# A change to a kernel

A Trainium2 kernel in raw Bass for eight cores. Each change is traced through the code before it is run; then its result is given, and at the end why.

## The inputs

From the reference program:

~~~python
D_MODEL = 1024
BATCH = 1
SEQ = 1024
DEPTH = 1
CHUNK = 64
LEFT_CHUNKS = 8
BAND_CHUNKS = LEFT_CHUNKS + 1
BAND = BAND_CHUNKS * CHUNK
MAX_REL = 128
N_REL = (CHUNK - 1) + MAX_REL + 1
CONV_WIDTH = D_MODEL // 2
CONV_KERNEL = 31
ATT_HEADS = 8
ATT_HEAD_DIM = 64
ATT_WIDTH = ATT_HEADS * ATT_HEAD_DIM
MEM_LEN = 256
MEM_HEADS = 4
MEM_HEAD_DIM = 128
MEM_WIDTH = MEM_HEADS * MEM_HEAD_DIM
N_BRANCHES = 3
D_FF = 2816
EPS = 1e-6
MASK_VALUE = -1e30
COL_CONV = 2 * CONV_WIDTH
COL_ATT = 3 * ATT_WIDTH
COL_MEM = MEM_WIDTH
COL_GATE = N_BRANCHES * D_MODEL
IN_COLS = COL_CONV + COL_ATT + COL_MEM + COL_GATE
kernel_name = "chunk_causal_hybrid_conformer_block"
_drawn_inputs = setup_inputs
def setup_inputs(seed: int = 0) -> dict:
    key = jax.random.key(seed)
    ks = jax.random.split(key, 24)
    L = DEPTH
    def nrm(k, shape, scale):
        return jax.random.normal(k, shape, jnp.float32) * scale
    def gain(k, shape):
        return 1.0 + nrm(k, shape, 0.05)
    return {
        "x": nrm(ks[0], (BATCH, SEQ, D_MODEL), 1.0),
        "mem": nrm(ks[1], (BATCH, MEM_LEN, D_MODEL), 1.0),
        "ffn1_norm": gain(ks[2], (L, D_MODEL)),
        "ffn1_w_up": nrm(ks[3], (L, D_MODEL, 2 * D_FF), D_MODEL ** -0.5),
        "ffn1_w_down": nrm(ks[4], (L, D_FF, D_MODEL), D_FF ** -0.5),
        "mix_norm": gain(ks[5], (L, D_MODEL)),
        "mem_norm": gain(ks[6], (L, D_MODEL)),
        "w_in": nrm(ks[7], (L, D_MODEL, IN_COLS), D_MODEL ** -0.5),
        "b_gate": nrm(ks[8], (L, N_BRANCHES * D_MODEL), 0.1),
        "conv_dw_w": nrm(ks[9], (L, CONV_KERNEL, CONV_WIDTH), CONV_KERNEL ** -0.5),
        "conv_dw_b": nrm(ks[10], (L, CONV_WIDTH), 0.02),
        "conv_ln_g": gain(ks[11], (L, CONV_WIDTH)),
        "conv_ln_b": nrm(ks[12], (L, CONV_WIDTH), 0.02),
        "conv_w_pw": nrm(ks[13], (L, CONV_WIDTH, D_MODEL), CONV_WIDTH ** -0.5),
        "att_rel_bias": nrm(ks[14], (L, ATT_HEADS, N_REL), 0.5),
        "att_w_o": nrm(ks[15], (L, ATT_WIDTH, D_MODEL), ATT_WIDTH ** -0.5),
        "mem_w_kv": nrm(ks[16], (L, D_MODEL, 2 * MEM_WIDTH), D_MODEL ** -0.5),
        "mem_w_o": nrm(ks[17], (L, MEM_WIDTH, D_MODEL), MEM_WIDTH ** -0.5),
        "w_out": nrm(ks[18], (L, D_MODEL, D_MODEL), D_MODEL ** -0.5),
        "ffn2_norm": gain(ks[19], (L, D_MODEL)),
        "ffn2_w_up": nrm(ks[20], (L, D_MODEL, 2 * D_FF), D_MODEL ** -0.5),
        "ffn2_w_down": nrm(ks[21], (L, D_FF, D_MODEL), D_FF ** -0.5),
        "final_norm": gain(ks[22], (D_MODEL,)),
    }
def setup_inputs(seed=0):
    import zlib
    import numpy as np
    out = dict(_drawn_inputs(seed))
    spreads = {}
    factors = {'mix_norm': 2.825,
     'mem_norm': 8.0,
     'b_gate': 4.669,
     'conv_dw_b': 15.666,
     'conv_ln_g': 10.698,
     'conv_ln_b': 29.339,
     'ffn2_norm': 3.012}
    for name, (base, spread) in spreads.items():
        noise = np.random.default_rng([zlib.crc32(name.encode()), seed]).standard_normal(out[name].shape)
        drawn = base * np.exp(spread * noise) if base else spread * noise
        out[name] = __import__('jax').numpy.asarray(drawn.astype(out[name].dtype))
    for name, factor in factors.items():
        out[name] = (out[name] * factor).astype(out[name].dtype)
    return out
~~~

## The kernel

This version passes the check below. Parts that the changes do not touch are left out, as marked.

~~~python
from contextlib import ExitStack
import concourse.bass as bass
from concourse import mybir
F32 = mybir.dt.float32
F32R = mybir.dt.float32r
ALU = mybir.AluOpType
ACT = mybir.ActivationFunctionType
AX = mybir.AxisListType
CORES = 8
P = 128
SEQ = 1024
OWN = SEQ // CORES
# ... lines 13 to 21 left out
CONV = 512
CT = CONV // P
# ... lines 24 to 26 left out
HEADS = 8
DH = 64
PAIRS = HEADS // 2
# ... lines 30 to 32 left out
MH = 4
# ... lines 34 to 36 left out
BANK = 512
# ... lines 38 to 44 left out
U_MV = U_MK + MH
U_CONV = U_MV + 4
U_Q = U_CONV + 2 * CT
U_MQ = U_Q + 4
U_K = U_MQ + 4
U_V = U_K + 4
U_GATE = U_V + 4
U_MIX = U_GATE + 24
U_OUT = U_MIX + 12
U_FFN2 = U_OUT + 8
UNITS = U_FFN2 + 6 * GROUPS
RAW = 8
CUT = 4
# ... lines 58 to 63 left out
WEIGHT_SUMS = (((1, 0), "add", (1, 1)), ((1, 1),), ((0, 0), "add", (0, 1)), ((0, 0),),
               ((0, 0), "add", (1, 1)), ((1, 0), "subtract", (0, 0)), ((0, 1), "subtract", (1, 1)))
ROW_SUMS = (((0, 0),), ((1, 0), "subtract", (0, 0)), ((1, 1),), ((0, 1), "subtract", (1, 1)),
# ... lines 67 to 90 left out
C_DWB = C_DW + CT * TAPS
C_LNG = C_DWB + CT
C_LNB = C_LNG + CT
N_PAR = C_LNB + CT
MEM_AT = tuple(range(2, 2 + KT))
MEM_ITEMS = MH // 2
ITEMS = MEM_ITEMS + HEADS
CONV_BRANCH, ATT_BRANCH, MEM_BRANCH = 0, 1, 2
MIX = tuple((b, c) for c in range(2) for b in (CONV_BRANCH, MEM_BRANCH, ATT_BRANCH))
GATE_BANK = (1, 2, 0, 1, 2, 0)
MIX_BANK = (1, 2, 0, 3, 4, 5)
# ... lines 102 to 119 left out
def lo_on_vector(u):
    return u >= U_Q
def raw_slot(u):
    if u < U_WIDE:
        return u % RAW, u - RAW if u >= RAW else None
    i = (u - U_WIDE) % (2 * RAW)
    return (RAW + i if i < RAW else (U_WIDE + i) % RAW), u - 2 * RAW if u >= U_WIDE + RAW else None
# ... lines 127 to 136 stand in the diff
    return (n, 0) if n < MEM_ITEMS else (MEM_ITEMS + (n - MEM_ITEMS) // 2, (n - MEM_ITEMS) % 2)
def ends_product(n):
    return n < MEM_ITEMS or (n - MEM_ITEMS) % 2 == 1
def program(nc, a, y_out):
    bias_rows = nc.dram_tensor("bias_rows", (HEADS, P, LOC), F32, kind="Internal").ap()
    with ExitStack() as ctx:
        def sem(name):
            return ctx.enter_context(nc.semaphore(name))
# ... lines 145 to 182 left out
        into = raw_region()
        into("f_raw", [P, F_RAW, UNIT])
        mem_tok = into("mem_tok", [P, MT, D])
        hi_region, lo_region = region(size([P, CUT, UNIT])), region(size([P, CUT, UNIT]))
        w_hi = hi_region()("w_hi", [P, CUT, UNIT], F32R)
        w_lo = lo_region()("w_lo", [P, CUT, UNIT], F32R)
        into = hi_region()
        f_hi, sums_a = into("f_hi", [P, F_CUT, PIECE], F32R), into("sums_a", [P, SUMS // 2, PIECE])
        into = lo_region()
# ... lines 192 to 195 left out
        mv_1 = fixed("mv_1", [P, BANK])
        h_region = region(2 * size([P, STRASSEN, KT // 2, HN]))
        into = h_region()
        s_hi = into("s_hi", [P, STRASSEN, KT // 2, HN], F32R)
        s_lo = into("s_lo", [P, STRASSEN, KT // 2, HN], F32R)
        into = h_region()
# ... lines 202 to 205 left out
        mk = into("mk", [P, MH, MEM])
        mv = (into("mv_0", [P, BANK]), mv_1)
        w_wide = h_region()("w_wide", [P, 2 * KT, LOC])
        x_region = region(size([P, KT, LOC]))
        into = x_region()
        x = into("x", [P, KT, LOC])
        into = x_region()
        q_tok, mq_tok = into("q_tok", [P, BANK]), into("mq_tok", [P, BANK])
        conv_in = into("conv_in", [P, CT, CROWS])
        qt, mqt = into("qt", [P, PAIRS, P]), into("mqt", [P, MH, P])
# ... lines 216 to 225 stand in the diff
        hid_hi, hid_lo, hid_whole = [], [], []
        for par in range(2):
            into = hid_regions[par]()
            hid_hi.append(into(f"hid_hi{par}", [P, 2, LOC], F32R))
            hid_lo.append(into(f"hid_lo{par}", [P, 2, LOC], F32R))
            into = hid_regions[par]()
            into(f"hid_beside{par}", [P, 2, LOC])
# ... lines 233 to 236 left out
        vals = hid_regions[0]()("vals", [P, LT, BANK])
        keys = hid_regions[1]()("keys", [P, PAIRS, LOC])
        into = hid_regions[1]()
        yt_hi, yt_lo = into("yt_hi", [P, KT, P], F32R), into("yt_lo", [P, KT, P], F32R)
        into = hid_regions[0]()
        y, y_part, h2 = into("y", [P, D]), into("y_part", [P, BANK]), into("h2", [P, D])
        junk = hid_regions[0]()("junk", [P, D])
        act_region = region(4 * size([P, LOC]))
        into = act_region()
        up_gate, up_value = into("up_gate", [P, 2, LOC]), into("up_value", [P, 2, LOC])
        into = act_region()
        sq_sum, std, rstd = into("sq_sum", [P, LOC]), into("std", [P, LOC]), into("rstd", [P, LOC])
        into = act_region()
        squared = [into(f"squared{i}", [P, KT // 2, HN]) for i in range(2)]
        diagonal = act_region()("diagonal", [P, LOC])
        into = act_region()
        bias, probs = into("bias", [P, 2, LOC]), into("probs", [P, 2, LOC])
        into = act_region()
        h2t_hi, h2t_lo = into("h2t_hi", [P, KT, P], F32R), into("h2t_lo", [P, KT, P], F32R)
        silu2 = into("silu2", [P, 2, 2 * P])
        memt_region = region(2 * size([P, KT, MEM]))
        into = memt_region()
        mem_hi, mem_lo = into("mem_hi", [P, KT, MEM], F32R), into("mem_lo", [P, KT, MEM], F32R)
        mem_sq = memt_region()("mem_sq", [P, MT, D])
# ... lines 261 to 267 stand in the diff
        hid2t_lo = into("hid2t_lo", [P, 2, 2, P], F32R)
        out = into("out", [P, D])
        ps = ctx.enter_context(nc.psum_tensor("ps", [P, 8 * BANK], F32))
        ps_banks = ps[:].rearrange("p (b c) -> p b c", b=8)
        def bank(b):
            return ps[:, b * BANK:(b + 1) * BANK]
        def halves(b):
            return ps_banks[:, b:b + 2, 0:HN]
        def split(t):
            return t.rearrange("p (i c) -> p i c", i=2)
        w_loaded = [sem(f"w_loaded{i}") for i in range(2 * RAW)]
        w_hi_done, w_lo_pool, w_lo_dve, w_used = sem("w_hi_done"), sem("w_lo_pool"), sem("w_lo_dve"), sem("w_used")
        const_ready, ident_ready, params_loaded = sem("const_ready"), sem("ident_ready"), sem("params_loaded")
        gain_loaded, direct_done, direct_out = sem("gain_loaded"), sem("direct_done"), sem("direct_out")
        x_loaded = {(k, r): sem(f"x_loaded{k}{r}") for k in range(2) for r in range(2)}
        f_sum_done, f_hi_done, f_lo_done, f_used = sem("f_sum_done"), sem("f_hi_done"), sem("f_lo_done"), sem("f_used")
        gained_done = {(k, r): sem(f"gained_done{k}{r}") for k in range(2) for r in range(2)}
        squared_done, squared_added = sem("squared_done"), sem("squared_added")
        gate_scaled, value_scaled = sem("gate_scaled"), sem("value_scaled")
        row_sum_done, s_hi_done, s_lo_pool, s_lo_dve = (
            sem("row_sum_done"), sem("s_hi_done"), sem("s_lo_pool"), sem("s_lo_dve"))
        mem_loaded, gates_loaded, mask_loaded, gains_loaded = (
            sem("mem_loaded"), sem("gates_loaded"), sem("mask_loaded"), sem("gains_loaded"))
        bias_loaded = [sem("bias_loaded0"), sem("bias_loaded1")]
        rows_stored, y_stored = sem("rows_stored"), sem("y_stored")
        sq_done, sum_done, total_done, std_done = sem("sq_done"), sem("sum_done"), sem("total_done"), sem("std_done")
        row_rcp_done, spread_done, rstd_spread = sem("row_rcp_done"), sem("spread_done"), sem("rstd_spread")
        rstd_done, scaled_done, h_hi_done, h_lo_done = (
            sem("rstd_done"), sem("scaled_done"), sem("h_hi_done"), sem("h_lo_done"))
        first_done, add_done = sem("first_done"), sem("add_done")
        silu_done, prod_done, hid_hi_done, hid_lo_done = (
            sem("silu_done"), sem("prod_done"), sem("hid_hi_done"), sem("hid_lo_done"))
        hid_lo_first = sem("hid_lo_first")
        down_done, acc_done = sem("down_done"), sem("acc_done")
        mem_sq_done, mem_std_done, mem_rstd_done, mem_scaled = (
            sem("mem_sq_done"), sem("mem_std_done"), sem("mem_rstd_done"), sem("mem_scaled"))
        mem_hi_done, mem_lo_done = sem("mem_hi_done"), sem("mem_lo_done")
        mk_out, mv_out, k_out, v_out = sem("mk_out"), sem("mv_out"), sem("k_out"), sem("v_out")
        x_turned, x_tok_done = sem("x_turned"), sem("x_tok_done")
        glu_sig_done, conv_in_done, tap_done, conv_turned = (
            sem("glu_sig_done"), sem("conv_in_done"), sem("tap_done"), sem("conv_turned"))
        ln_sum_done, ln_mean_done, ln_sq_done, ln_std_done = (
# ... lines 310 to 320 stand in the diff
        res_done, res_sq_done, res_sum_done, res_std_done, res_rstd_done = (
            sem("res_done"), sem("res_sq_done"), sem("res_sum_done"), sem("res_std_done"), sem("res_rstd_done"))
        h2_done, h2_turned, h2t_hi_done, h2t_lo_done = (
            sem("h2_done"), sem("h2_turned"), sem("h2t_hi_done"), sem("h2t_lo_done"))
        silu2_done, prod2_done, hid2_turned, hid2t_hi_done, hid2t_lo_done = (
            sem("silu2_done"), sem("prod2_done"), sem("hid2_turned"), sem("hid2t_hi_done"), sem("hid2t_lo_done"))
        gained_out, out_done, out_done_act = sem("gained_out"), sem("out_done"), sem("out_done_act")
        def in_two(t):
            return t.rearrange("p (i c) -> p i c", i=2)
        def raw(u):
            i = raw_slot(u)[0]
            return in_two(w_raw[:, i, :]) if i < RAW else w_wide[:, 2 * (i - RAW):2 * (i - RAW) + 2, 0:PIECE]
        def lo_wait(engine, u):
            engine.wait_ge(w_lo_dve if lo_on_vector(u) else w_lo_pool, lo_count(u))
        def cut_lo(engine, ops, u, done):
            engine.wait_ge(w_hi_done, sum(map(is_cut, range(u + 1))))
            ops.tensor_tensor(in_two(w_lo[:, u % CUT, :]), raw(u), in_two(w_hi[:, u % CUT, :].bitcast(F32)),
                              ALU.subtract).then_inc(done, 1)
# ... lines 339 to 343 left out
        def f_raw_wait(engine, f):
            engine.wait_ge(w_loaded[f % F_RAW], 16 * (f // F_RAW + 1))
# ... lines 346 to 374 left out
        def cut_rows(ops, engine, m, chunk, done):
            engine.wait_ge(s_hi_done, 2 * ROW_ORDER.index(m) + chunk + 1)
            s = slice(2 * chunk, 2 * chunk + 2)
            ops.tensor_tensor(s_lo[:, m, s, :], whole_rows(m, chunk), s_hi[:, m, s, :].bitcast(F32),
                              ALU.subtract).then_inc(done, 1)
        def cut_piece(pool, p):
            pool.wait_ge(f_hi_done, p + 1)
            nc.gpsimd.tensor_tensor(f_lo[:, f_slot(p), :], whole_piece(p)[0], f_hi[:, f_slot(p), :].bitcast(F32),
                                    ALU.subtract).then_inc(f_lo_done, 1)
        def hidden(g, t):
            return hid_whole[g % 2][:, t, :]
        def hidden_lo(ops, engine, g, t, done):
            engine.wait_ge(hid_hi_done, 2 * g + (1 - t) + 1)
            ops.tensor_tensor(hid_lo[g % 2][:, t, :], hidden(g, t), hid_hi[g % 2][:, t, :].bitcast(F32),
                              ALU.subtract).then_inc(done, 1)
        block = ctx.enter_context(nc.Block())
        @block.sync
        def _(sp):
            def load_rows(k, r):
                cols = slice(r * HN, (r + 1) * HN)
                tiles = slice(k * KT // 2, (k + 1) * KT // 2)
# ... lines 396 to 411 left out
            for f in range(F_UNITS):
# ... lines 413 to 416 left out
                sp.dma_start(w_raw[:, f % F_RAW, :], a["weights"][f]).then_inc(w_loaded[f % F_RAW], 16)
            for u in range(UNITS):
                if U_WIDE <= u < U_MIX + 2 * RAW:
                    sp.wait_ge(w_used, U_GATE + (u - U_WIDE) * 3 // 4)
                slot, before = raw_slot(u)
                if before is not None and is_cut(before):
                    lo_wait(sp, before)
# ... lines 424 to 429 left out
                sp.dma_start(raw(u), in_two(a["weights"][F_UNITS + u])).then_inc(w_loaded[slot], 16)
            sp.wait_ge(out_done, 1)
            sp.dma_start(y_out[:, 0:BANK], out[:, 0:BANK]).then_inc(y_stored, 16)
# ... lines 433 to 465 left out
        def _(pe):
            def step(dst, stationary, moving, start, stop):
                (sh, sl), (mh, ml) = stationary, moving
                nc.tensor.matmul(dst, sh, mh, start=start, stop=False)
                nc.tensor.matmul(dst, sh, ml, start=False, stop=False)
                return nc.tensor.matmul(dst, sl, mh, start=False, stop=stop)
            def both(hi, lo, *at):
                return hi[at], lo[at]
            ALL = slice(None)
            def weight(u, at_col, width):
                s = (ALL, u % CUT, slice(at_col, at_col + width))
                return both(w_hi, w_lo, *s)
            def rows(k, half):
                return both(h_hi, h_lo, ALL, k, slice(half * HN, (half + 1) * HN))
# ... lines 480 to 487 left out
            def spread_factors():
                pe.wait_ge(spread_done, 1)
                for r in range(LT):
                    to = 6 * BANK + r * P
# ... lines 492 to 514 left out
            def up(g, j):
# ... lines 516 to 525 left out
                for k in range(KT // 2):
                    if g == 1 and k % 2 == 0:
                        row_lo_wait(pe, m, k // 2)
                    mm = step(bank(j % 4)[:, 0:HN], both(f_hi, f_lo, ALL, f_slot(p), slice(k * P, (k + 1) * P)),
                              both(s_hi, s_lo, ALL, m, k), k == 0, k == KT // 2 - 1)
# ... lines 531 to 534 left out
            def down(g, d):
# ... lines 536 to 557 left out
                for k in range(2):
                    slot = f_slot(piece_down(g, d // 4, k))
                    for half in range(2):
                        a_hid = both(hid_hi[g % 2], hid_lo[g % 2], ALL, k, slice(half * HN, (half + 1) * HN))
                        mm = step(pair((d + 2) % 4, half),
                                  both(f_hi, f_lo, ALL, slot, slice(d % 4 * P, (d % 4 + 1) * P)),
# ... lines 564 to 580 left out
            for t in range(MH):
                u = U_MK + t
                lo_wait(pe, u)
                pe.wait_ge(acc_done, KT * (GROUPS - 1) + 6 + t // 2 + 1)
                for k in range(KT):
                    mm = step(bank(t)[:, 0:MEM], weight(u, k * P, P), both(mem_hi, mem_lo, ALL, k), k == 0, k == KT - 1)
# ... lines 587 to 590 left out
            for j in range(4):
                u = U_MV + j
                lo_wait(pe, u)
                for i in range(2):
                    k = 2 * j + i
                    for m in range(MT):
                        mm = step(bank(6 + m), both(mem_hi, mem_lo, ALL, k, slice(m * P, (m + 1) * P)),
                                  weight(u, i * BANK, BANK), k == 0, k == KT - 1)
                mm.then_inc(w_used, 1)
            for t in range(CT):
                pe.wait_ge(mk_out, t + 1)
                for i in range(2):
                    u = U_CONV + 2 * t + i
                    pe.wait_ge(w_loaded[raw_slot(u)[0]], 16 * raw_count(u))
                    for k in range(KT):
                        if t == 0 and i == 0:
                            pe.wait_ge(scaled_done, k + 1)
                        mm = nc.tensor.matmul(bank(t)[:, i * GATE_AT:i * GATE_AT + CROWS],
                                              w_raw[:, raw_slot(u)[0], k * P:(k + 1) * P], scaled[1][:, k, HN - CROWS:HN],
# ... lines 610 to 618 left out
            def own(k):
                return both(h_hi, h_lo, ALL, k, slice(BACK, LOC))
            def project(b, u, j):
                lo_wait(pe, u)
                for i in range(2):
                    k = 2 * j + i
                    mm = step(bank(b), own(k), weight(u, i * BANK, BANK), k == 0, k == KT - 1)
# ... lines 626 to 632 left out
            for j in range(4):
                project(4, U_Q + j, j)
# ... lines 635 to 638 left out
            for t in range(PAIRS):
                u = U_K + t
                lo_wait(pe, u)
# ... lines 642 to 645 left out
                for k in range(KT):
                    for half in range(2):
                        mm = step(pair(t % 2, half), weight(u, k * P, P), rows(k, half), k == 0, k == KT - 1)
# ... lines 649 to 652 left out
            for j in range(4):
                u = U_V + j
                lo_wait(pe, u)
                for i in range(2):
                    k = 2 * j + i
                    for r in range(LT):
                        if k == 0 and r == LT - 1:
                            pe.wait_ge(k_out, 3)
                        mm = step(bank(V_BANK[r]), both(h_hi, h_lo, ALL, k, slice(r * P, (r + 1) * P)),
                                  weight(u, i * BANK, BANK), k == 0, k == KT - 1)
                mm.then_inc(w_used, 1)
                if j == 0:
                    pe.wait_ge(tap_done, CT * TAPS)
                    for t in range(CT):
                        mm = nc.tensor.transpose(bank(1)[:, t * P:(t + 1) * P], conv[:, t, :], ident[:])
                    mm.then_inc(conv_turned, 1)
                if j == 2:
                    pe.wait_ge(ln_done, 1)
                    pe.wait_ge(k_out, PAIRS)
                    for t in range(CT):
# ... lines 673 to 675 left out
            def gate(n):
                p, j = n // 4, n % 4
                if j == 0:
                    if p == 1:
                        pe.wait_ge(ct_done, CT)
# ... lines 681 to 687 left out
            def scores(n):
                if n == 0:
                    pe.wait_ge(v_out, 1)
                elif n <= MEM_ITEMS:
# ... lines 692 to 694 left out
                if n < MEM_ITEMS:
# ... lines 696 to 699 left out
                else:
                    h = n - MEM_ITEMS
                    r, t = slice(DH * (h % 2), DH * (h % 2 + 1)), h // 2
# ... lines 703 to 706 left out
            def turn_probs(n):
# ... lines 708 to 712 left out
                for i in range(2 * MT if n < MEM_ITEMS else LT):
                    to = 5 * BANK + i * P
                    mm = nc.tensor.transpose(ps[:, to:to + P], probs[:, n % 2, i * P:(i + 1) * P], ident[:])
                mm.then_inc(p_turned, 1)
            def values(n):
                m, _ = probs_of(n)
                at_col = m % 2 * 2 * P
                pe.wait_ge(pt_out, n + 1)
# ... lines 721 to 727 stand in the diff
                        for s in range(MT):
                            mm = nc.tensor.matmul(bank(7)[:, at_col + e * P:at_col + (e + 1) * P],
                                                  mv[s][:, h * P:(h + 1) * P], pt[m % 2][:, e, s * P:(s + 1) * P],
                                                  start=s == 0, stop=s == MT - 1)
                else:
                    t = m - MEM_ITEMS
                    for s in range(LT):
                        mm = nc.tensor.matmul(bank(7)[:, at_col:at_col + 2 * P], vals[:, s, t * P:(t + 1) * P],
# ... lines 736 to 750 stand in the diff
                    scores(n)
                for i in range(2):
                    if 2 + 2 * n + i < 4 * len(MIX):
                        gate(2 + 2 * n + i)
                if n >= 1:
# ... lines 756 to 767 stand in the diff
            def turn_y(c):
                pe.wait_ge(y_done, 3 * c + 3)
                for i in range(4):
                    k = 4 * c + i
                    mm = nc.tensor.transpose(bank(6 + c)[:, i * P:(i + 1) * P], y[:, k * P:(k + 1) * P], ident[:])
                mm.then_inc(y_turned, 1)
            turn_y(0)
# ... lines 775 to 781 left out
            for n, (c, j) in enumerate(OUT_ORDER):
# ... lines 783 to 790 left out
                u = U_OUT + n
                lo_wait(pe, u)
                for i in range(2):
                    k = 2 * j + i
                    mm = step(bank(c), both(yt_hi, yt_lo, ALL, k), weight(u, i * BANK, BANK), k == 0, k == KT - 1)
                mm.then_inc(w_used, 1)
            def up2(g, js):
                for j in js:
# ... lines 799 to 803 left out
                    lo_wait(pe, u)
                    for i in range(2):
                        k = 2 * j + i
                        mm = step(bank(2 + g % 2), both(h2t_hi, h2t_lo, ALL, k), weight(u, i * BANK, BANK),
# ... lines 808 to 817 left out
            def down2(g):
                pe.wait_ge(hid2t_lo_done, g + 1)
                for c in range(2):
# ... lines 821 to 823 left out
                    lo_wait(pe, u)
                    for i in range(2):
                        mm = step(bank(c), both(hid2t_hi, hid2t_lo, ALL, g % 2, i), weight(u, i * BANK, BANK),
# ... lines 827 to 839 left out
        def _(act):
            cut_to = [0]
            def split_hi(n):
                for u in filter(is_cut, range(cut_to[0], min(n, UNITS))):
                    act.wait_ge(w_loaded[raw_slot(u)[0]], 16 * raw_count(u))
                    if u >= CUT:
                        act.wait_ge(w_used, cut_before(u) + 1)
                    else:
                        act.wait_ge(f_used, min(len(ALL_PIECES) - F_CUT + 2 * (u + 1), len(ALL_PIECES)))
                    nc.scalar.activation(in_two(w_hi[:, u % CUT, :]), raw(u), ACT.Copy).then_inc(w_hi_done, 1)
                cut_to[0] = max(cut_to[0], n)
            def after(u):
                split_hi(u + CUT)
                act.wait_ge(w_used, u + 1)
            def copy(dst, src, done, scale=1.0):
                nc.scalar.activation(dst, src, ACT.Copy, scale=scale).then_inc(done, 1)
            def first_squares(k, r):
# ... lines 857 to 859 left out
                tiles, cols = slice(k * KT // 2, (k + 1) * KT // 2), slice(r * HN, (r + 1) * HN)
# ... lines 861 to 870 left out
            def deviation():
                act.wait_ge(total_done, 2)
                nc.scalar.activation(split(std[:]), halves(4), ACT.Sqrt, bias=eps[:],
                                     scale=1.0 / D).then_inc(std_done, 1)
            def round_rows(i):
                half, k = 1 - i // KT, i % KT
                act.wait_ge(scaled_done, i + 1)
                copy(h_hi[:, k, half * HN:(half + 1) * HN], scaled[half][:, k, :], h_hi_done)
            def load_table(function):
                nc.scalar.activation(spare[:], eps[:], function)
            gain = slice(C_FFN1, C_FFN1 + KT)
# ... lines 882 to 885 left out
            def round_pieces(n):
                for p in range(pieces_cut[0], min(n, len(ALL_PIECES))):
# ... lines 888 to 894 left out
                    copy(f_hi[:, f_slot(p), :], src, f_hi_done)
                pieces_cut[0] = max(pieces_cut[0], min(n, len(ALL_PIECES)))
            def begin_results(g, j):
# ... lines 898 to 900 left out
                for tile, half, sign in FIRST[j // 2]:
                    e = nc.scalar.activation(result(j % 2, tile, half), bank(j % 4)[:, 0:HN], ACT.Copy,
                                             scale=sign)
                e.then_inc(first_done, 1)
            def round_rows_1(m):
                for chunk in range(2):
# ... lines 907 to 910 left out
                    copy(s_hi[:, m, 2 * chunk:2 * chunk + 2, :], whole_rows(m, chunk), s_hi_done)
# ... lines 912 to 925 left out
            copy(rstd1[:], ps[:, 6 * BANK:6 * BANK + LOC], rstd_done)
# ... lines 927 to 947 left out
            def round_hidden_1(g, t):
                act.wait_ge(prod_done, 2 * g + (1 - t) + 1)
                copy(hid_hi[g % 2][:, t, :], hidden(g, t), hid_hi_done)
# ... lines 951 to 975 left out
            split_hi(U_MK + 1)
# ... lines 977 to 982 left out
            for k in range(KT):
                act.wait_ge(acc_done, KT * (GROUPS - 1) + k + 1)
                squares(k)
                if k == 3:
                    split_hi(U_MK + 2)
            split_hi(U_MK + CUT)
            deviation()
            split_hi(U_MK + 1 + CUT)
            def keep_memory_keys(t):
                act.wait_ge(w_used, U_MK + t + 1)
                copy(mk[:, t, :], bank(t)[:, 0:MEM], mk_out)
            for i in range(2 * KT):
                round_rows(i)
                if i % 2 == 1:
                    split_hi(U_MK + i // 2 + 2 + CUT)
                    if 1 <= i // 2 <= MH:
                        keep_memory_keys(i // 2 - 1)
            after(U_MV + 3)
            for m in range(MT):
                copy(mv[m][:], bank(6 + m), mv_out)
            def load_bias(h):
                if h >= 2:
                    act.wait_ge(max_done, MEM_ITEMS + h - 1)
# ... lines 1006 to 1010 left out
            for t in range(CT):
                after(U_CONV + 2 * t + 1)
# ... lines 1013 to 1018 left out
            def turned_queries(n, dst):
                act.wait_ge(q_turned, n + 1)
                copy(dst[:].rearrange("p t c -> p (t c)"), bank(6 + n), qt_out)
            after(U_Q + 3)
            copy(q_tok[:], bank(4), q_out, scale=DH ** -0.5)
            after(U_MQ + 3)
            copy(mq_tok[:], bank(5), q_out, scale=P ** -0.5)
            turned_queries(0, qt)
            for t in range(PAIRS):
                after(U_K + t)
                copy(split(keys[:, t, :]), halves(2 * (t % 2)), k_out)
# ... lines 1030 to 1034 left out
            nc.scalar.activation(conv_tok[:], bank(1), ACT.Copy, accum_out=lcol[:, 0:1]).then_inc(ln_sum_done, 1)
            act.wait_ge(ln_mean_done, 1)
            nc.scalar.activation(ct[:].rearrange("p t c -> p (t c)"), bank(1), ACT.Square, bias=lcol[:, 1:2],
                                 accum_out=lcol[:, 2:3]).then_inc(ln_sq_done, 1)
            act.wait_ge(ln_sq_done, 1)
            nc.scalar.activation(lcol[:, 3:4], lcol[:, 2:3], ACT.Sqrt, bias=eps[:],
                                 scale=1.0 / CONV).then_inc(ln_std_done, 1)
            load_table(ACT.Silu)
            after(U_V + 2)
            act.wait_ge(ln_turned, 1)
            for t in range(CT):
                nc.scalar.activation(ct[:, t, :], bank(2)[:, t * P:(t + 1) * P], ACT.Silu,
# ... lines 1047 to 1053 stand in the diff
            def exps(n):
                c = 2 * (n % 2)
                act.wait_ge(max_done, n + 1)
                if n < MEM_ITEMS:
                    for e in range(2):
                        i = nc.scalar.activation(probs[:, n % 2, e * MEM:(e + 1) * MEM],
                                                 bank(3)[:, e * MEM:(e + 1) * MEM], ACT.Exp,
# ... lines 1061 to 1066 left out
            def probs_out(n):
                m, e = probs_of(n)
                act.wait_ge(p_turned, n + 1)
                if m >= 2:
                    act.wait_ge(pv_done, m - 1)
                if n < MEM_ITEMS:
                    copy(pt[m % 2][:, :, 0:MEM], split(bank(5)), pt_out)
                else:
                    copy(pt[m % 2][:, e, :], ps[:, 5 * BANK:5 * BANK + LOC], pt_out)
            def round_out(m):
# ... lines 1077 to 1087 stand in the diff
                    if MEM_ITEMS <= n < HEADS:
                        load_bias(n)
                split_hi(min(U_GATE + 2 + 2 * n + 1, U_MIX - 1) + CUT)
                if n >= 1:
                    probs_out(n - 1)
                if n >= 2 and ends_product(n - 2):
                    round_out(probs_of(n - 2)[0])
            def gate_cols(i):
                b, c = MIX[i]
# ... lines 1097 to 1112 stand in the diff
            def own_square(n, c):
                act.wait_ge(res_done, 2 * n + c + 1)
                s = slice(c * BANK, (c + 1) * BANK)
                nc.scalar.activation(junk[:, s], x_tok[:, s], ACT.Square,
                                     accum_out=xcol[:, n, c:c + 1]).then_inc(res_sq_done, 1)
            def own_deviation(n):
                act.wait_ge(res_sum_done, n + 1)
# ... lines 1120 to 1122 left out
            def round_own(c):
                act.wait_ge(h2_turned, c + 1)
                copy(h2t_hi[:, 4 * c:4 * c + 4, :].rearrange("p k c -> p (k c)"), bank(4 + c), h2t_hi_done)
            split_hi(U_OUT + 5 + CUT)
            load_table(ACT.Sqrt)
            split_hi(U_OUT + 6 + CUT)
            round_own(0)
            own_square(0, 0)
            split_hi(U_OUT + 8 + CUT)
            round_own(1)
            split_hi(U_FFN2 + 1 + CUT)
            own_square(0, 1)
            own_deviation(0)
            split_hi(U_FFN2 + 2 + CUT)
            load_table(ACT.Silu)
            def round_hidden(g):
# ... lines 1139 to 1141 left out
                copy(hid2t_hi[:, g % 2, :, :].rearrange("p i c -> p (i c)"), bank(6 + g % 2)[:, 0:2 * P],
                     hid2t_hi_done)
            for g in range(GROUPS):
                if g >= 1:
                    split_hi(up_unit(U_FFN2, g, 1) + CUT)
# ... lines 1147 to 1155 left out
            split_hi(UNITS - 1)
            round_hidden(GROUPS - 1)
            split_hi(UNITS)
# ... lines 1159 to 1163 left out
            s = slice(BANK, 2 * BANK)
            copy(out[:, s], out[:, s], out_done_act, scale=xcol[:, 1, 4:5])
# ... lines 1166 to 1168 left out
        def _(dve):
            cut_to = [0]
            def split_lo(n):
                for u in range(cut_to[0], min(n, UNITS)):
                    if is_cut(u) and lo_on_vector(u):
                        cut_lo(dve, nc.vector, u, w_lo_dve)
                cut_to[0] = max(cut_to[0], n)
            def cut(dst, whole, hi, done):
                nc.vector.tensor_tensor(dst, whole, hi.bitcast(F32), ALU.subtract).then_inc(done, 1)
# ... lines 1178 to 1185 left out
            def normalise():
                for half in (1, 0):
                    s = slice(half * HN, (half + 1) * HN)
# ... lines 1189 to 1193 left out
                    for k in range(KT + 1):
# ... lines 1195 to 1199 left out
                        if k > 0:
                            dve.wait_ge(h_hi_done, i)
                            cut(h_lo[:, k - 1, s], scaled[half][:, k - 1, :], h_hi[:, k - 1, s], h_lo_done)
            sums_made = [0]
            def make_sums(n):
                for p in range(sums_made[0], min(n, len(ALL_PIECES))):
# ... lines 1206 to 1217 left out
                    nc.vector.tensor_tensor(sum_of(q), b0, b1,
                                            ALU.add if op == "add" else ALU.subtract).then_inc(f_sum_done, 1)
                sums_made[0] = max(sums_made[0], min(n, len(ALL_PIECES)))
            def sum_rows(m):
# ... lines 1222 to 1227 left out
                for c in range(2):
                    s = slice(2 * c, 2 * c + 2)
                    nc.vector.tensor_tensor(row_sums[:, i % 3, s, :], gained_block(*first)[:, s, :],
                                            gained_block(*second)[:, s, :],
                                            ALU.add if op == "add" else ALU.subtract).then_inc(row_sum_done, 1)
            def add_results(g, j):
                m, part = j // 2, j % 2
                dve.wait_ge(f_used, piece_up(g, j) + 1)
                for e, block_at in enumerate(ADDED[m]):
# ... lines 1237 to 1243 left out
                    nc.vector.tensor_tensor(c, c, bank(j % 4)[:, 0:HN],
                                            ALU.subtract if m in SUBTRACTED else ALU.add).then_inc(add_done, 1)
# ... lines 1246 to 1302 left out
            def cut_memory(k):
                dve.wait_ge(mem_hi_done, k + 1)
                nc.vector.scalar_tensor_tensor(
# ... lines 1306 to 1308 left out
                    op0=ALU.mult, op1=ALU.subtract).then_inc(mem_lo_done, 1)
            def add_down(g, d):
# ... lines 1311 to 1313 left out
                nc.vector.scalar_tensor_tensor(out=split(x[:, d, :]), in0=halves(2 * ((d + 2) % 4)), scalar=0.5,
                                               in1=split(x[:, d, :]), op0=ALU.mult, op1=ALU.add).then_inc(acc_done, 1)
# ... lines 1316 to 1367 left out
            for c in range(2):
                dve.wait_ge(x_turned, c + 1)
                nc.vector.tensor_copy(x_tok[:, c * BANK:(c + 1) * BANK], bank(6 + c)).then_inc(x_tok_done, 1)
            taps_of = [[] for _ in range(CT)]
            def taps(count, tiles):
                while count and any(len(n) < TAPS for n in taps_of[:tiles]):
# ... lines 1374 to 1389 left out
            for t in range(CT):
                if t == CT - 1:
                    split_lo(U_Q + 2)
# ... lines 1393 to 1395 left out
                if t == CT - 1:
                    split_lo(U_Q + CUT)
                else:
                    taps((10, 16, 10)[t], t + 1)
            for u in range(U_Q, U_K):
                split_lo(u + 1 + CUT)
                taps(3, CT)
            for u in range(U_K, U_V):
                taps(16, CT)
                split_lo(u + 1 + CUT)
            taps(CT * TAPS, CT)
            dve.wait_ge(ln_sum_done, 1)
            nc.vector.tensor_scalar(lcol[:, 1:2], lcol[:, 0:1], -1.0 / CONV, None, ALU.mult).then_inc(ln_mean_done, 1)
            dve.wait_ge(ln_std_done, 1)
            nc.vector.reciprocal(lcol[:, 4:5], lcol[:, 3:4]).then_inc(ln_rstd_done, 1)
# ... lines 1411 to 1418 stand in the diff
                if r == 2:
                    split_lo(U_GATE + CUT)
                nc.vector.tensor_copy(vals[:, r, :], bank(V_BANK[r])).then_inc(v_out, 1)
            def maxima(n):
                c = 2 * (n % 2)
                dve.wait_ge(qk_done, n + 1)
                if n < MEM_ITEMS:
                    nc.vector.tensor_reduce(stat[:, 0, c:c + 2], split(bank(3)), AX.X, ALU.max,
                                            negate=True).then_inc(max_done, 1)
                else:
                    h = n - MEM_ITEMS
                    dve.wait_ge(bias_masked, h + 1)
                    dve.wait_ge(p_turned, n - 1)
                    nc.vector.tensor_tensor_reduce(split(probs[:, n % 2, :]), halves(3), split(bias[:, h % 2, :]), -1.0,
                                                   BIG, ALU.add, ALU.min, stat[:, 0, c:c + 1]).then_inc(max_done, 1)
            def normalise_probs(n):
                c = 2 * (n % 2)
                w = 2 if n < MEM_ITEMS else 1
                dve.wait_ge(exp_done, n + 1)
                nc.vector.reciprocal(stat[:, 2, c:c + w], stat[:, 1, c:c + w]).then_inc(rcp_done, 1)
                dve.wait_ge(rcp_done, n + 1)
                for e in range(w):
# ... lines 1441 to 1456 stand in the diff
            def logits(i):
                dve.wait_ge(w_used, U_GATE + 4 * i + 4)
                if i == 0:
                    dve.wait_ge(gates_loaded, 16)
                s = gates[:, gate_cols(i)]
                nc.vector.tensor_tensor(s, bank(GATE_BANK[i]), s, ALU.add).then_inc(logits_done, 1)
            for n in range(ITEMS + 1):
                if n < ITEMS:
                    maxima(n)
                split_lo(min(U_GATE + 2 + 2 * n + 1, U_MIX - 1) + CUT)
                if n < ITEMS:
# ... lines 1468 to 1475 stand in the diff
                sig, src = gates[:, gate_cols(i)], bank(MIX_BANK[i])
                dve.wait_ge(w_used, U_MIX + 2 * i + 2)
                dve.wait_ge(sig_done, i + 1)
                if i % 3 == 0:
                    nc.vector.tensor_tensor(y[:, s], sig, src, ALU.mult).then_inc(y_done, 1)
                else:
                    dve.wait_ge(y_done, i)
                    nc.vector.tensor_tensor(y_part[:], sig, src, ALU.mult).then_inc(y_part_done, 1)
                    dve.wait_ge(y_part_done, i - i // 3)
                    nc.vector.tensor_tensor(y[:, s], y[:, s], y_part[:], ALU.add).then_inc(y_done, 1)
            def cut_y(c):
                dve.wait_ge(yt_hi_done, c + 1)
# ... lines 1488 to 1499 stand in the diff
            def add_out(c):
                s = slice(c * BANK, (c + 1) * BANK)
                dve.wait_ge(w_used, U_OUT + 6 + 2 * c)
                nc.vector.tensor_tensor(x_tok[:, s], x_tok[:, s], bank(c), ALU.add).then_inc(res_done, 1)
                dve.wait_ge(res_done, c + 1)
                if c == 0:
                    dve.wait_ge(gains_loaded, 32)
                nc.vector.tensor_tensor(h2[:, s], x_tok[:, s], g_ffn2[:, s], ALU.mult).then_inc(h2_done, 1)
            def cut_own(c):
                s = slice(4 * c, 4 * c + 4)
                dve.wait_ge(h2t_hi_done, c + 1)
                cut(h2t_lo[:, s, :].rearrange("p k c -> p (k c)"), bank(4 + c),
# ... lines 1512 to 1520 left out
            split_lo(U_OUT + 5 + CUT)
# ... lines 1522 to 1524 left out
            split_lo(U_OUT + 7 + CUT)
            own_partial(0)
            cut_own(1)
            split_lo(U_FFN2 + CUT)
            own_factor(0)
            split_lo(U_FFN2 + 1 + CUT)
            def cut_hidden(g):
                dve.wait_ge(hid2t_hi_done, g + 1)
                cut(hid2t_lo[:, g % 2, :, :].rearrange("p i c -> p (i c)"), bank(6 + g % 2)[:, 0:2 * P],
                    hid2t_hi[:, g % 2, :, :].rearrange("p i c -> p (i c)"), hid2t_lo_done)
            for g in range(GROUPS):
                if g >= 1:
                    split_lo(up_unit(U_FFN2, g, 1) + CUT)
                    cut_hidden(g - 1)
                split_lo(up_unit(U_FFN2, g, 3) + CUT)
# ... lines 1540 to 1545 left out
            split_lo(UNITS - 1)
            cut_hidden(GROUPS - 1)
            split_lo(UNITS)
            for c in range(2):
                s = slice(c * BANK, (c + 1) * BANK)
# ... lines 1551 to 1558 left out
            nc.vector.tensor_scalar(out[:, 0:BANK], out[:, 0:BANK], xcol[:, 1, 4:5], None, ALU.mult).then_inc(out_done, 1)
def stream(inputs):
    import numpy as np
    def cut(w, rows, width):
        w = np.asarray(w)
        r, c = w.shape
        b = w.reshape(r // rows, rows // P, P, c // width, width)
        return b.transpose(0, 3, 2, 1, 4).reshape(r // rows, c // width, P, rows // P * width)
    def stationary(w):
        return list(cut(w, D, P)[0])
    def moving(w):
        b = cut(w, 2 * P, BANK)
# ... lines 1571 to 1577 left out
    a0, m0 = 2 * CONV, 2 * CONV + 3 * HEADS * DH
    g0 = m0 + MH * P
    width = HEADS * DH
    def ffn(up, down, units_of_up):
        gate, value = np.split(up[0], 2, axis=1)
        down = cut(down[0], 2 * P, BANK)
        return interleave([units_of_up(gate[:, s], value[:, s]) for s in
                           (slice(2 * P * g, 2 * P * (g + 1)) for g in range(GROUPS))], list(down))
    def tiles(gate, value):
        return [t for pair in zip(stationary(gate)[::-1], stationary(value)[::-1]) for t in pair]
    mem_keys, mem_values = np.split(inputs["mem_w_kv"][0], 2, axis=1)
# ... lines 1589 to 1594 left out
    for b, c in MIX:
        units += moving(w_in[:, g0 + b * D + c * BANK:g0 + b * D + (c + 1) * BANK])
    branches = {b: inputs[n][0] for b, n in ((CONV_BRANCH, "conv_w_pw"), (MEM_BRANCH, "mem_w_o"), (ATT_BRANCH, "att_w_o"))}
    for b, c in MIX:
        units += moving(branches[b][:, c * BANK:(c + 1) * BANK])
# ... lines 1600 to 1605 left out
def kernel(**inputs):
# ... lines 1607 to 1612 left out
    params = np.concatenate(
        [columns(inputs[n].reshape(-1)) for n in ("ffn1_norm", "mix_norm", "mem_norm")]
        + [inputs["conv_dw_w"][0].reshape(TAPS, CT, P).transpose(2, 1, 0).reshape(P, CT * TAPS)]
# ... lines 1616 to 1632 left out
    for core in range(CORES):
# ... lines 1634 to 1650 left out
~~~

## The check

Each version is built for the chip and then run in the instruction-level simulator with its race detector on. The run must end, and the outputs must be finite and agree with the reference within bounds. A version can fail by a data race, a semaphore race, a deadlock, NaN or inf, wrong values, a read of memory that it has not written, or a refusal by the build. The simulator fills memory that was never written with NaN and refuses most reads of bytes that still belong to an earlier tile.

## Change 1, to the kernel above

~~~diff
--- before.py
+++ after.py
@@ -127,10 +127,14 @@
 def raw_count(u):
     return ((F_UNITS // F_RAW if raw_slot(u)[0] < F_RAW else 0)
             + sum(raw_slot(v)[0] == raw_slot(u)[0] for v in range(u + 1)))
+PLAIN = ((U_CONV, U_Q), (U_MIX, U_OUT))
 def is_cut(u):
-    return not U_CONV <= u < U_Q
+    return not any(start <= u < end for start, end in PLAIN)
 def cut_before(u):
-    return u - CUT - (U_Q - U_CONV) if U_Q <= u < U_Q + CUT else u - CUT
+    for start, end in PLAIN:
+        if end <= u < end + CUT:
+            return u - CUT - (end - start)
+    return u - CUT
 def lo_count(u):
     return sum(is_cut(v) and lo_on_vector(v) == lo_on_vector(u) for v in range(u + 1))
 def probs_of(n):
@@ -216,10 +220,9 @@
         glu_sig = into("glu_sig", [P, 2, CROWS])
         conv = into("conv", [P, CT, P])
         conv_tok = into("conv_tok", [P, CONV])
-        om_hi, om_lo = into("om_hi", [P, MH, P], F32R), into("om_lo", [P, MH, P], F32R)
+        om = into("om", [P, MH, P])
         into = x_region()
         ct = into("ct", [P, CT, P])
-        ct_hi, ct_lo = into("ct_hi", [P, CT, P], F32R), into("ct_lo", [P, CT, P], F32R)
         both_hid_at = at[0]
         hid_regions = [region(4 * size([P, LOC])) for _ in range(2)]
         assert at[0] - both_hid_at == size([P, KT, LOC])
@@ -261,7 +264,7 @@
         row_sums = memt_region()("row_sums", [P, 3, KT // 2, HN])
         into = memt_region()
         pt = [into(f"pt{i}", [P, 2, LOC]) for i in range(2)]
-        o_hi, o_lo = into("o_hi", [P, PAIRS, P], F32R), into("o_lo", [P, PAIRS, P], F32R)
+        o = into("o", [P, PAIRS, P])
         into = memt_region()
         hid2 = into("hid2", [P, 2, 2 * P])
         hid2t_hi = into("hid2t_hi", [P, 2, 2, P], F32R)
@@ -310,11 +313,10 @@
             sem("ln_sum_done"), sem("ln_mean_done"), sem("ln_sq_done"), sem("ln_std_done"))
         ln_rstd_done, ln_done, ln_turned, ct_done = (
             sem("ln_rstd_done"), sem("ln_done"), sem("ln_turned"), sem("ct_done"))
-        ct_hi_done, ct_lo_done = sem("ct_hi_done"), sem("ct_lo_done")
         q_out, q_turned, qt_out = sem("q_out"), sem("q_turned"), sem("qt_out")
         bias_masked, qk_done, max_done, exp_done = sem("bias_masked"), sem("qk_done"), sem("max_done"), sem("exp_done")
         rcp_done, norm_done, p_turned, pt_out = sem("rcp_done"), sem("norm_done"), sem("p_turned"), sem("pt_out")
-        pv_done, o_hi_done, o_lo_done = sem("pv_done"), sem("o_hi_done"), sem("o_lo_done")
+        pv_done, o_done = sem("pv_done"), sem("o_done")
         logits_done, sig_done, y_part_done, y_done = (
             sem("logits_done"), sem("sig_done"), sem("y_part_done"), sem("y_done"))
         y_turned, yt_hi_done, yt_lo_done = sem("y_turned"), sem("yt_hi_done"), sem("yt_lo_done")
@@ -721,7 +723,7 @@
                 if m == 0:
                     pe.wait_ge(v_out, 4)
                 else:
-                    pe.wait_ge(o_lo_done, m)
+                    pe.wait_ge(o_done, m)
                 if n < MEM_ITEMS:
                     for e in range(2):
                         h = 2 * n + e
@@ -736,15 +738,15 @@
                                               pt[m % 2][:, :, s * P:(s + 1) * P], start=s == 0, stop=s == LT - 1)
                 mm.then_inc(pv_done, 1)
             def branch(i):
-                operand = {CONV_BRANCH: (ct_hi, ct_lo), MEM_BRANCH: (om_hi, om_lo), ATT_BRANCH: (o_hi, o_lo)}[MIX[i][0]]
+                operand = {CONV_BRANCH: ct, MEM_BRANCH: om, ATT_BRANCH: o}[MIX[i][0]]
                 if i < 3:
                     pe.wait_ge(logits_done, 4 + i)
                 for j in range(2):
                     u = U_MIX + 2 * i + j
-                    lo_wait(pe, u)
+                    pe.wait_ge(w_loaded[raw_slot(u)[0]], 16 * raw_count(u))
                     for k in range(2):
-                        mm = step(bank(MIX_BANK[i]), both(*operand, ALL, 2 * j + k), weight(u, k * BANK, BANK),
-                                  j == 0 and k == 0, j == 1 and k == 1)
+                        mm = nc.tensor.matmul(bank(MIX_BANK[i]), operand[:, 2 * j + k, :], raw(u)[:, k, :],
+                                              start=j == 0 and k == 0, stop=j == 1 and k == 1)
                     mm.then_inc(w_used, 1)
             for n in range(ITEMS + 1):
                 if n < ITEMS:
@@ -756,12 +758,11 @@
                     turn_probs(n - 1)
                 if n >= 2 and ends_product(n - 2):
                     values(n - 2)
-            pe.wait_ge(ct_lo_done, 1)
             branch(0)
             values(ITEMS - 1)
-            pe.wait_ge(o_lo_done, MEM_ITEMS)
+            pe.wait_ge(o_done, MEM_ITEMS)
             branch(1)
-            pe.wait_ge(o_lo_done, MEM_ITEMS + PAIRS)
+            pe.wait_ge(o_done, MEM_ITEMS + PAIRS)
             branch(2)
             branch(3)
             branch(4)
@@ -1047,7 +1048,6 @@
                                      scale=params[:, C_LNG + t:C_LNG + t + 1],
                                      bias=params[:, C_LNB + t:C_LNB + t + 1]).then_inc(ct_done, 1)
             act.wait_ge(ct_done, CT)
-            copy(ct_hi[:], ct[:], ct_hi_done)
             load_table(ACT.Exp)
             after(U_V + 3)
             split_hi(U_GATE + 2 + CUT)
@@ -1077,11 +1077,11 @@
                 act.wait_ge(pv_done, m + 1)
                 b = bank(7)[:, m % 2 * 2 * P:(m % 2 + 1) * 2 * P]
                 if m < MEM_ITEMS:
-                    copy(om_hi[:, 2 * m:2 * m + 2, :], split(b), o_hi_done)
+                    copy(om[:, 2 * m:2 * m + 2, :], split(b), o_done)
                 else:
                     t = m - MEM_ITEMS
-                    nc.scalar.activation(o_hi[0:DH, t, :], b[0:DH, 0:P], ACT.Copy)
-                    copy(o_hi[DH:P, t, :], b[DH:P, P:2 * P], o_hi_done)
+                    nc.scalar.activation(o[0:DH, t, :], b[0:DH, 0:P], ACT.Copy)
+                    copy(o[DH:P, t, :], b[DH:P, P:2 * P], o_done)
             for n in range(ITEMS + 1):
                 if n < ITEMS:
                     exps(n)
@@ -1097,16 +1097,13 @@
                 return slice(b * D + c * BANK, b * D + (c + 1) * BANK)
             for i in range(len(MIX)):
                 if i == 2:
-                    split_hi(U_MIX + 2 + CUT)
                     round_out(probs_of(ITEMS - 1)[0])
-                if i >= 2:
-                    split_hi(U_MIX + i + 1 + CUT)
+                split_hi(U_OUT + i - 1)
                 act.wait_ge(logits_done, i + 1)
                 nc.scalar.activation(gates[:, gate_cols(i)], gates[:, gate_cols(i)], ACT.Sigmoid).then_inc(sig_done, 1)
             def round_y(c):
                 act.wait_ge(y_turned, c + 1)
                 copy(yt_hi[:, 4 * c:4 * c + 4, :].rearrange("p k c -> p (k c)"), bank(6 + c), yt_hi_done)
-            split_hi(U_MIX + 9 + CUT)
             round_y(0)
             split_hi(U_OUT + 2 + CUT)
             round_y(1)
@@ -1411,8 +1408,6 @@
             dve.wait_ge(ln_rstd_done, 1)
             nc.vector.tensor_scalar(conv_tok[:], conv_tok[:], lcol[:, 1:2], lcol[:, 4:5], ALU.add,
                                     ALU.mult).then_inc(ln_done, 1)
-            dve.wait_ge(ct_hi_done, 1)
-            cut(ct_lo[:], ct[:], ct_hi[:], ct_lo_done)
             split_lo(U_GATE + 2)
             dve.wait_ge(w_used, U_V + 4)
             for r in range(LT):
@@ -1441,16 +1436,6 @@
                     s = probs[:, n % 2, e * MEM:(e + 1) * MEM] if n < MEM_ITEMS else probs[:, n % 2, :]
                     i = nc.vector.tensor_scalar(s, s, stat[:, 2, c + e:c + e + 1], None, ALU.mult)
                 i.then_inc(norm_done, 1)
-            def cut_out(m):
-                dve.wait_ge(o_hi_done, m + 1)
-                b = bank(7)[:, m % 2 * 2 * P:(m % 2 + 1) * 2 * P]
-                if m < MEM_ITEMS:
-                    cut(om_lo[:, 2 * m:2 * m + 2, :], split(b), om_hi[:, 2 * m:2 * m + 2, :], o_lo_done)
-                else:
-                    t = m - MEM_ITEMS
-                    for r, s in ((slice(0, DH), slice(0, P)), (slice(DH, P), slice(P, 2 * P))):
-                        i = nc.vector.tensor_tensor(o_lo[r, t, :], b[r, s], o_hi[r, t, :].bitcast(F32), ALU.subtract)
-                    i.then_inc(o_lo_done, 1)
             def gate_cols(i):
                 b, c = MIX[i]
                 return slice(b * D + c * BANK, b * D + (c + 1) * BANK)
@@ -1468,8 +1453,6 @@
                     normalise_probs(n)
                 if n % 2 == 0 and n >= 2:
                     logits(n // 2 - 1)
-                if n >= 2 and ends_product(n - 2):
-                    cut_out(probs_of(n - 2)[0])
             logits(len(MIX) - 1)
             def mix(i):
                 s = slice(MIX[i][1] * BANK, (MIX[i][1] + 1) * BANK)
@@ -1488,12 +1471,10 @@
                 s = slice(4 * c, 4 * c + 4)
                 cut(yt_lo[:, s, :].rearrange("p k c -> p (k c)"), bank(6 + c),
                     yt_hi[:, s, :].rearrange("p k c -> p (k c)"), yt_lo_done)
-            split_lo(U_MIX + 1 + CUT)
-            cut_out(probs_of(ITEMS - 1)[0])
             for i in range(len(MIX)):
                 if i == 5:
                     cut_y(0)
-                split_lo(U_MIX + 2 * i + 1 + CUT)
+                split_lo(U_OUT + i - 1)
                 mix(i)
             split_lo(U_OUT + 1 + CUT)
             cut_y(1)
~~~

### Trace

1. The hunks, in order.
- `PLAIN`, `is_cut`, `cut_before`: units U_MIX..U_OUT-1 are no longer cut. Touches `w_hi`/`w_lo` slots and the counts of `w_hi_done`, `w_lo_dve`.
- x_region: `om_hi`, `om_lo` become `om`; `ct_hi`, `ct_lo` go, `ct` stays.
- memt_region: `o_hi`, `o_lo` become `o`.
- Semaphores: `ct_hi_done`, `ct_lo_done`, `o_hi_done`, `o_lo_done` go; `o_done` comes.
- PE `values`: waits `o_done` instead of `o_lo_done` (bank 7).
- PE `branch`: one fp32 matmul from `raw(u)` after `w_loaded`, banks 1, 2, 0, 3, 4, 5.
- PE tail: the `ct_lo_done` wait goes; the others become `o_done`.
- ACT: the `ct_hi` copy goes; `round_out` writes `om`/`o` and increments `o_done`; `split_hi` now runs to U_OUT+i-1.
- DVE: the `ct` cut with its `ct_hi_done` wait goes; `cut_out` and both its calls, with the `o_hi_done` waits, go; `split_lo` runs to U_OUT+i-1.

2. Slots of the cut. With U_MK taken as base 0, the printed sums give U_CONV 8, U_Q 16, U_GATE 32, U_MIX 56, U_OUT 68. Does unit 68 take a free slot? 68 % 4 = 0, and `cut_before(68)` = 68-4-12 = 52, also slot 0, a gate unit. Unit 71 gives 55, slot 3. Unit 72 is outside `end <= u < end + CUT`, so it gives 68, slot 0. Unit 16 gives 16-4-8 = 4, as before. `lo_count` and the sum in `cut_lo` both call `is_cut`, so they shrink together. This closes.

3. Could a cut of a U_OUT unit deadlock? ACT at i=2 reaches `split_hi(U_OUT + 1)`, which cuts unit 68 after `w_used` 53; at i=5 it reaches unit 71 after `w_used` 56. All are gate completions, and no branch is needed for these counts. DVE makes the same units at the same i. The throttle `U_GATE + (u - U_WIDE) * 3 // 4` uses a constant whose value is left out. Unit 72 goes into the raw slot of unit 56 (`u - 2 * RAW`), which is now plain. `if before is not None and is_cut(before)` skips it, and what follows for a plain `before` is in left-out lines 424 to 429. That case already existed for the conv units. Nothing printed decides it.

4. Operands of `branch`. `raw(u)[:, k, :]` is 512 fp32 columns of `w_raw` or of `w_wide[..., 0:PIECE]`; `operand[:, 2 * j + k, :]` is [128, 128] fp32 with four tiles for each of `ct`, `om`, `o`. The output is 512 fp32, one bank, which the Trainium skill's PSUM page gives as the limit. The first product (j=0, k=0) has start, the last has stop. The writer of the weights is the DMA behind `w_loaded`, and the wait is `16 * raw_count(u)`. Legal.

5. Is `ct` ready for branch(0) without `ct_lo_done`? `gate` has, for p == 1, `pe.wait_ge(ct_done, CT)`, and gate 4 is issued in the item loop before branch(0). ACT also waits for `ct_done` before its table load. branch(3) reads `ct` again; the printed overlay of those bytes is `q_tok`, which has been turned by then. Closes.

6. Is `o_done` right for bank 7? ACT increments it once per m: m=0, 1 for `om`, m=2..5 for `o`, total 6. `values` for m waits `o_done >= m`, so product m-1 has been read out before PE writes bank 7 again, and the half shared with m-2 is free too. `pe.wait_ge(o_done, 2)` precedes branch(1) and `pe.wait_ge(o_done, 6)` precedes branch(2). The first of the two head copies has no increment, but the later one on the same ACT queue does, and the skill's PSUM page calls the ScalarE queue strict FIFO. Closes.

7. Banks 3, 4 and 5 for the later branches: `o_done` 6 comes from the last `round_out`, which ACT issues after `exps(9)` and `probs_out(9)`. `exps(9)` waited for `max_done` 10, so the DVE read is done too. Closes.

8. Which orders hung on the removed DVE waits? `ct_hi_done` stood ahead of the copies into `vals`, which read V banks and write hid_regions[0]. Those copies still wait for `w_used` U_V+4. The `o_hi_done` wait in the last `cut_out` stood directly ahead of the `mix` loop, so what `mix` writes has to be looked at.

9. `mix(0)` executes `nc.vector.tensor_tensor(y[:, s], sig, src, ALU.mult)` with s = 0:512. `y` comes from `into = hid_regions[0]()`, first in the region, bytes 0 to 2047 for those columns. `vals = hid_regions[0]()("vals", [P, LT, BANK])` starts at the same base, so `vals[:, 0, :]` is exactly bytes 0 to 2047. `mix(1)` writes `y_part`, bytes 4096 to 6143, which is `vals[:, 2, :]`.

10. Who still reads `vals`? PE's tail is branch(0), `values(ITEMS - 1)`, wait, branch(1). ITEMS is 10, so `values(9)` has m = 5, t = 3, and reads `vals[:, s, 384:512]` for s = 0..4. In the loop's last trip n = 10, `ends_product(8)` is (8-2) % 2 == 0, false, so `values(9)` runs only in the tail, after branch(0).

11. Does anything order `mix(0)` behind `values(9)`? Its waits are `dve.wait_ge(w_used, U_MIX + 2)` and `dve.wait_ge(sig_done, 1)`.
- `w_used` U_MIX+2 is met by the last matmul of branch(0), issued before `values(9)`; `values` increments only `pv_done`.
- `sig_done` 1 comes from ACT at i = 0, which waits for `logits_done` 1. The last `round_out`, the one that waits for `pv_done` 6, comes at i == 2.
- DVE's earlier work is `logits(5)`, which waits for `w_used` U_GATE+24, and `normalise_probs(9)`, which precedes the PE product.
- `split_lo(U_OUT - 1)` at i = 0 adds no wait, since no uncut vector unit remains below it.
No path leads from `values(9)` to `mix(0)`. Before the change, DVE's `cut_out(5)` waited for `o_hi_done` 6, which followed `pv_done` 6 and therefore the reads of `vals`.

12. Is the overlap real in time? When branch(0) ends, PE starts on s = 0 of `vals` and DVE is released to write the same bytes at the same moment. The engines are unsynchronised except by semaphores, as the skill's overview says. `mix(1)` needs `w_used` U_MIX+4, which comes after PE's `o_done` wait and so after the reads; only `mix(0)` is exposed.

13. Remaining places: `mix(2)` and later follow branch(2), after `o_done` 6. `cut_y(0)` at i = 5 needs `yt_hi_done` 1, from `round_y(0)` after ACT's loop, which has no wait on `mix(5)`. No cycle in the printed lines.

14. Weighing: the counts, slots, operands and bank 7 order hold. The one fault is the DVE write of `y[:, 0:512]` over `vals[:, 0, :]` with nothing ordering it against PE's `values(9)`, and it is unordered on every schedule. The forecast is a reported data race in SBUF; wrong attention values would only be a consequence of it.

Verdict before the run: it fails with a data race (chance of passing: 4 in 100).

### Result

The version failed with a data race.

~~~text
RaceCondition: Single-core race (core 0)
WRITE(y_109) without proper synchronization with prior op READ(vals_105) which is PE instruction #3672, but this WRITE is only synchronized with PE instructions through #3671.
Prior Instruction I-5401 :  PE Matmult wait:S[o_done]>=5 out=[dt.float32@ps_set+3840:[[4096, 128], [1, 256]]] in=[dt.float32@pt1_131_set:[[1280, 128], [640, 2], [1, 128]], dt.float32@vals_105_set+384:[[2560, 128], [1, 128]]] start_tensor_calc=True stop_tensor_calc=False tile_size=(128, 128) tile_position=(0, 0) 
Current Instruction I-9440 : DVE TensorTensor wait:S[sig_done]>=1 out=[dt.float32@y_109_set:[[1024, 128], [1, 512]]] in=[dt.float32@gates_75_set:[[3072, 128], [1, 512]], dt.float32@ps_set+512:[[4096, 128], [1, 512]]] op=AluOpType.mult  update:S[y_done]++1
  F
~~~

## Trying a fix

Steps 9 to 12 found it: WRITE(y_109) is `mix(0)`, READ(vals_105) #3672 the first matmul of `values(9)`, with `o_done` 5, and #3671 ends `branch(0)`. Deleting `cut_out(5)` removed the order. DVE must wait for `pv_done` 6 before the mix loop.

~~~diff
--- before.py
+++ after.py
@@ -1455,4 +1455,5 @@
                     logits(n // 2 - 1)
             logits(len(MIX) - 1)
+            dve.wait_ge(pv_done, MEM_ITEMS + PAIRS)
             def mix(i):
                 s = slice(MIX[i][1] * BANK, (MIX[i][1] + 1) * BANK)
~~~

`pv_done` 6 comes with the last matmul of `values(9)`, after all reads of `vals`, so `y`, `y_part` and `h2` are all covered. PE reaches it without later DVE work: `logits(5)`, the gate cuts and `normalise_probs(9)` come earlier on DVE, so no cycle shows. Six products make the count exactly 6. What remains is a fault that the first one hid, chiefly the reload of plain raw slots in left-out lines, or the fp32 branch values. Chance of passing: 88 in 100.

The patched version passed the check.

The check confirms that the wait orders the write, and it found no second fault behind the first; the patched version was not run on a chip. The patch cures the fault without undoing any part of the change. It gives up only the overlap of `mix(0)` with `values(9)`, which was the race itself. The left-out handling of plain raw slots, named in the forecast as a remaining risk, also passed.

## Why change 1 failed

The deciding rule is in the Trainium skill's overview: engines run in parallel and only semaphores order them. Before the change, the last `cut_out` protected these lines: its wait for `o_hi_done` 6 followed `pv_done` 6 and stood ahead of the mix loop on DVE. A chip could be harmed too, by corrupt attention values when the write lands first; this was not run.

The trace in hindsight. The forecast of the trace was right. Steps 9 to 11 decided it.

Step 12 is false in its reason, "comes after PE's `o_done` wait and so after the reads". The wait before branch(1) is `pe.wait_ge(o_done, MEM_ITEMS)`, that is 2, and says nothing of `values(9)`. mix(1) is safe because branch(1) follows `values(9)` on PE, whose matmuls complete in program order.

Step 5 is false in "the printed overlay of those bytes is `q_tok`": `x` starts there as well.

Step 3 left the raw slot of unit 72 to left-out lines; the pass of the patched version settles that doubt for the check.

To carry over. When a change removes an engine's work together with its waits, look at the later reads and writes on that engine, and at what waits for its later signals, and check whether the removed wait was also what ordered them behind another engine's accesses to the same bytes, here those of an overlaid buffer.
